# A change to a kernel

A Trainium2 kernel in raw Bass. Each change is traced through the code before it is run; then its result is given, and at the end why.

## The inputs

From the reference program:

~~~python
D_MODEL = 1024
BATCH = 1
SEQ = 256
DEPTH = 2
CHUNK = 64
N_META = 16
D_MIX = D_MODEL
D_POOL = D_MIX // 4
D_CONV = D_MIX // 4
D_RET = D_MIX - D_POOL - D_CONV
POOL_WINDOWS = (2, 4, 8, 16)
N_POOL_GROUPS = len(POOL_WINDOWS)
POOL_GROUP = D_POOL // N_POOL_GROUPS
CONV_WIDTH = 31
RET_HEADS = 4
RET_HEAD_DIM = D_RET // RET_HEADS
ROPE_BASE = 10000.0
D_FF = ((8 * D_MODEL // 3 + 63) // 64) * 64
D_IN = D_POOL + 2 * D_CONV + 4 * D_RET
DEEPNORM_ALPHA = (2.0 * DEPTH) ** 0.25
DEEPNORM_BETA = (8.0 * DEPTH) ** -0.25
LN_EPS = 1e-5
GRID_W = 64
CTX_LEN = 256
EPS = 1e-6
NEG_INF = -1e30
NA_HEADS = 8
NA_HEAD_DIM = 64
NA_WIN_ROWS = 8
NA_WIN_COLS = 16
NA_WIDTH = NA_HEADS * NA_HEAD_DIM
ML_HEADS = 4
ML_HEAD_DIM = 128
ML_WIDTH = ML_HEADS * ML_HEAD_DIM
ML_CHUNK = 128
ML_CONV = 3
ML_GATES = 4 * ML_HEADS
EVEN_IN = 3 * NA_WIDTH + 4 * ML_WIDTH + ML_GATES
EVEN_OUT = NA_WIDTH + ML_WIDTH
MLA_HEADS = 16
MLA_NOPE = 64
MLA_ROPE = 32
MLA_V = 64
MLA_Q_RANK = 256
FFN_CONV = 3
def setup_inputs(seed=0):
    out = dict(first_inputs(seed))
    for name, value in second_inputs(seed + 1).items():
        if name != "x":
            out[name + "_2"] = value
    return out
def setup_inputs(seed=0):
    import zlib
    import numpy as np
    out = dict(_drawn_inputs(seed))
    spreads = {}
    factors = {'pool_scale': 5.704,
     'conv_db': 8.0,
     'conv_ln_g': 5.882,
     'conv_ln_b': 8.0,
     'ret_gn_g': 5.728,
     'ffn_conv_b_2': 4.321,
     'ev_conv_b_2': 8.0,
     'ev_rpb_2': 8.0,
     'od_q_norm_g_2': 8.0,
     'od_kv_norm_g_2': 3.17}
    for name, (base, spread) in spreads.items():
        noise = np.random.default_rng([zlib.crc32(name.encode()), seed]).standard_normal(out[name].shape)
        drawn = base * np.exp(spread * noise) if base else spread * noise
        out[name] = jnp.asarray(drawn.astype(out[name].dtype))
    for name, factor in factors.items():
        out[name] = (out[name] * factor).astype(out[name].dtype)
    return out
~~~

## The kernel

This version passes the check below. Parts that the changes do not touch are left out, as marked.

~~~python
import math
from contextlib import ExitStack
import numpy as np
import concourse.bass as bass
from concourse import mybir
ALU = mybir.AluOpType
ACT = mybir.ActivationFunctionType
AX = mybir.AxisListType
F32 = mybir.dt.float32
F32R = mybir.dt.float32r
P = 128
D = 1024
CT = D // P
META = 16
SEQ = 256
CTX = 256
L1 = META + SEQ
# ... lines 18 to 25 left out
RH = 4
# ... lines 27 to 37 left out
POOL_STEPS = 9
# ... lines 39 to 55 left out
V_LNG, V_LNB, V_PS, V_DW, V_DB, V_CG, V_CB, V_GN = 0, 24, 48, 50, 112, 114, 116, 118
NV = 122
def build(nc, A, out):
    with ExitStack() as ctx:
        def sem(name):
            return ctx.enter_context(nc.semaphore(name))
# ... lines 62 to 78 left out
        VEC = small.put("VEC", [NV])
# ... lines 80 to 84 left out
        MOD = MODF[:, :, :].rearrange("p (l m) g -> p l m g", l=DEPTH)
# ... lines 86 to 89 left out
        EPS5 = small.put("EPS5", [1])
# ... lines 91 to 93 left out
        X = place("X", "X", 0, [CT, L2])
        XL = X[:, :, X0:L2]
        norm = Row("N")
        PL = norm.put("PL", [CT, L1])
        XHI1 = norm.put("XHI1", [CT, L1], F32R)
        SLF = place("N", "SLF", CT * L1, [CT, L1])
        XLO1 = norm.put("XLO1", [CT, L1], F32R)
        SUM1 = norm.put("SUM1", [2, L1])
        MH = norm.put("MH", [L1])
# ... lines 103 to 106 left out
        T1 = place("N", "T1", 0, [2, L1])
        T2 = place("N", "T2", 2 * L1, [2, L1])
# ... lines 109 to 114 left out
        QK = mixg.put("QK", [8, L1])
        SLM = place("G", "SLM", 0, [CT, L1])
        V1 = mixg.put("V1", [3, 512])
        OT = mixg.put("OT", [RH, L1])
        GS = mixg.put("GS", [RH, L1])
        ST = mixg.put("ST", [2, 3, L1])
        OSQ = mixg.put("OSQ", [RH, L1])
        GSTD = mixg.put("GSTD", [L1])
        CSG = mixg.put("CSG", [2, L1])
        CY = mixg.put("CY", [2, L1])
        ACC = mixg.put("ACC", [2, L1])
# ... lines 126 to 130 left out
        IC = mixb.put("IC", [2, L1])
        PW = mixb.put("PW", [2, P])
        PWC = mixb.put("PWC", [4, P])
        XP = mixb.put("XP", [2, 16 + L1])
        YPH = place("B", "YPH", mixb.at, [2, L1], F32R)
        YPL = place("B", "YPL", mixb.at + 2 * L1, [2, L1], F32R)
        PT_ = [mixb.put(f"PT{n}", [2, 16 + L1]) for n in range(4)]
        WN = mixb.put("WN", [2, L1])
        PM = mixb.put("PM", [2, L1])
        CSTD = mixb.put("CSTD", [L1])
# ... lines 141 to 205 left out
        PS = ctx.enter_context(nc.psum_tensor("PS", [P, 8, 512], F32))
# ... lines 207 to 221 left out
        def item(qk, keys, scale, v, rows, o, bias=None):
            return {"qk": qk, "keys": keys, "scale": scale, "v": v, "rows": rows, "out": o, "bias": bias}
        def na_item(h, t):
            q = slice(64 * (h % 2), 64 * (h % 2) + 64)
            keys = CTX if t < 2 else L2
            c = slice(P * (t % 2), P * (t % 2) + P)
# ... lines 228 to 231 left out
        def mla_item(h, t):
            q = slice(64 * (h % 2), 64 * (h % 2) + 64)
            c = slice(t * P, (t + 1) * P)
# ... lines 235 to 249 left out
        def tokens(q):
            return slice(META if q >= 4 else 0, L1)
# ... lines 252 to 260 left out
        w1_high, w1_split, unit1_done, tile_out = sem("w1_high"), sem("w1_split"), sem("unit1_done"), sem("tile_out")
# ... lines 262 to 264 left out
        in_mean, in_centred, in_squared, in_var = sem("in_mean"), sem("in_centred"), sem("in_squared"), sem("in_var")
        half_added, half_mean, half_copied, x_shifted = (sem("half_added"), sem("half_mean"), sem("half_copied"),
                                                         sem("x_shifted"))
        tile_taken, tile_squared, sum_added, square_added = (sem("tile_taken"), sem("tile_squared"), sem("sum_added1"),
                                                             sem("square_added"))
        ln_mean, ln_power, ln_dsq, ln_var = sem("ln_mean"), sem("ln_power"), sem("ln_dsq"), sem("ln_var")
# ... lines 271 to 278 stand in the diff
        xp_copied, pool_step, pooled = sem("xp_copied"), sem("pool_step"), sem("pooled")
        y_high, y_low, gs_done = sem("y_high"), sem("y_low"), sem("gs_done")
        cv_mean, cv_centred, cv_squared, cv_var, cv_std, cv_rstd, cv_normed, cv_silu, pw_done = (
            sem("cv_mean"), sem("cv_centred"), sem("cv_squared"), sem("cv_var"), sem("cv_std"), sem("cv_rstd"),
            sem("cv_normed"), sem("cv_silu"), sem("pw_done"))
        gn_var, gn_std, gn_rstd, gn_spread, gn_z, gn_y = (sem("gn_var"), sem("gn_std"), sem("gn_rstd"),
# ... lines 285 to 347 left out
        earlier = [max((m for m in range(n) if slot_of[m] == slot_of[n]), default=None) for n in range(UNITS)]
# ... lines 349 to 365 left out
        class Steps:
            def __init__(self, eng, s, base=0, total=None):
                self.eng, self.s, self.base, self.n, self.total = eng, s, base, 0, total
            def did(self, ins):
                self.n += 1
                ins.then_inc(self.s, 1)
                return ins
            def wait(self, back=0):
                self.eng.wait_ge(self.s, self.base + (self.n - back))
            def link(self, ins):
                self.did(ins)
                self.wait()
            def end(self):
                assert self.total is None or self.n == self.total, (self.n, self.total)
        def mm(pe, o, w, x, first, last):
            return pe.matmul(o, w, x, start=first, stop=last)
        def bc(t, n):
            return t.rearrange("p (o n) -> p o n", o=1).to_broadcast([P, n, t.shape[-1]])
        block = ctx.enter_context(nc.Block())
        @block.sync
        def _(sp):
            def load_unit(n, src):
# ... lines 388 to 391 left out
                sp.dma_start(RAW[:, slot_of[n], 0:w], src[:, 0:w]).then_inc(w1_loaded[slot_of[n]], 16)
# ... lines 393 to 419 left out
        def _(pool):
# ... lines 421 to 435 left out
            pool.memset(EPS5[:, :], 1e-5).then_inc(start_set, 1)
# ... lines 437 to 439 left out
            def add_halves(q):
                pool.wait_ge(ln_out, 8 * q + 8)
                tk = tokens(q)
                pool.tensor_tensor(SUM1[:, :, tk], XL[:, 0:2, tk], XL[:, 2:4, tk], ALU.add).then_inc(half_added, 1)
                for c in (2, 3):
                    pool.wait_ge(half_added, 3 * q + c - 1)
                    pool.tensor_tensor(SUM1[:, :, tk], SUM1[:, :, tk], XL[:, 2 * c:2 * c + 2, tk], ALU.add)\
                        .then_inc(half_added, 1)
            def shift_x(q):
                pool.wait_ge(half_copied, q + 1)
                tk = tokens(q)
                for c in range(4):
                    pool.tensor_tensor(PL[:, 2 * c:2 * c + 2, tk], XL[:, 2 * c:2 * c + 2, tk], bc(MH[:, tk], 2),
                                       ALU.subtract).then_inc(x_shifted, 1)
            def add_tiles(q):
                tk = tokens(q)
                s = SUM1[:, 0, tk]
                for j in range(1, 7):
# ... lines 458 to 460 left out
                    pool.tensor_tensor(s, PL[:, 0, tk] if j == 1 else s, PL[:, j, tk], ALU.add).then_inc(sum_added, 1)
            def ffn(l, b):
                i, q = 2 * l + b, 3 * l + 2 * b
                add_halves(q)
                for step in range(FFN_STEPS):
# ... lines 466 to 468 left out
                    if step == 6:
                        shift_x(q)
                        if i == 3:
                            pool.wait_ge(x_shifted, 4 * 6)
# ... lines 473 to 478 left out
            def mixer(l):
                q, base = 3 * l + 1, POOL_STEPS * l
                pool.wait_ge(ada_done, 6 * (2 * l + 1))
                for dst, src in ((RC[:, :], A["rope_c"]), (RS[:, :, :], A["rope_s"]), (DT[:, :, :, :], A["decay"]),
                                 (IC[:, :, :], A["inv_count"]), (PW[:, :, :], A["pool_w"][l, :, :, :]),
                                 (PWC[:, :, :], A["conv_pw"][l, :, :, :])):
                    pool.dma_start(dst, src).then_inc(tab1_loaded, 16)
                pool.wait_ge(tile_out, 8 * q)
                pool.memset(CP[:, :, 0:TAPS - 1], 0.0).then_inc(pads_set, 1)
# ... lines 488 to 513 stand in the diff
                        pool.wait_ge(tile_out, 8 * q + 8)
                    ada_load(12 * (2 * l + 1) + h)
            for l in range(DEPTH):
                ffn(l, 0)
                mixer(l)
                ffn(l, 1)
# ... lines 520 to 545 left out
            for odd in range(2):
                pool.wait_ge(pool2_step, QUERY_SET - 2 + odd)
                q = slice(64 * odd, 64 * odd + 64)
# ... lines 549 to 552 left out
            for n in range(2):
                pool.dma_start(BIASES[n][:, :, :, :, :], A["bias"][:, 4 * n:4 * n + 4, :, :, :]).then_inc(tab_loaded, 16)
# ... lines 555 to 575 left out
        def _(pe):
# ... lines 577 to 588 left out
            def two_units_first(n, e):
                tk = tokens(e) if e == 5 else slice(0, L1)
                for z in range(2):
                    pe.wait_ge(w1_split, n + z + 1)
# ... lines 593 to 606 left out
            def unit_tile(n, j, bank, hi, lo, tk=slice(0, L1)):
                for k in range(CT):
                    last = three(PS[:, bank, tk], n, j * CT + k, hi[:, k, tk], lo[:, k, tk], k == 0, k == CT - 1)
                return last
            def unit(n, bank, hi, lo, tk=slice(0, L1)):
                pe.wait_ge(w1_split, n + 1)
# ... lines 613 to 650 left out
            def ffn1(l, b):
# ... lines 652 to 655 left out
                for f in range(2, FT):
                    if f >= 3:
                        pe.wait_ge(gated, FT * i + f - 2)
                    unit(u0 + f, 2 * (f % 3), XHI1, XLO1, tk).then_inc(unit1_done, 1)
# ... lines 660 to 664 left out
                for d in range(DN_EARLY):
                    pe.wait_ge(w1_split, u0 + FT + d + 1)
                    pe.wait_ge(g_low, FT * i + 2 * d + 2)
                    for kk in range(2):
                        k = 2 * d + kk
                        for j in (6, 2, 3, 4, 5, 7, 0, 1):
                            if k == 0 and j == 6:
                                pe.wait_ge(half_copied, q + 1)
# ... lines 673 to 683 left out
                pe.wait_ge(w1_split, u0 + FFN_STEPS)
# ... lines 685 to 698 left out
            def mixer(l):
# ... lines 700 to 702 left out
                unit(u0 + 2, 4, XHI1, XLO1).then_inc(unit1_done, 1)
                pe.wait_ge(conv_in, l + 1)
                unit(u0 + 3, 0, XHI1, XLO1).then_inc(unit1_done, 1)
                mean_half(q)
                unit(u0 + 4, 2, XHI1, XLO1).then_inc(unit1_done, 1)
                pe.wait_ge(rotated, 4 * l + 1)
                unit(u0 + 5, 4, XHI1, XLO1).then_inc(unit1_done, 1)
                def token_major(n, bank):
                    pe.wait_ge(w1_split, n + 1)
                    for t, (c0, w) in enumerate(((0, P), (P, P), (2 * P, META))):
                        o = PS[0:w, bank + t // 2, 256 * (t % 2):256 * (t % 2) + 256]
                        for k in range(CT):
                            wh, wl = (t_[:, n % SLOTS, k * 256:(k + 1) * 256] for t_ in (WHI1, WLO1))
                            xh, xl = (t_[:, k, c0:c0 + w] for t_ in (XHI1, XLO1))
                            mm(pe, o, xh, wh, k == 0, False)
                            mm(pe, o, xh, wl, False, False)
# ... lines 719 to 735 stand in the diff
                    pe.wait_ge(v_centred, 2 * l + h // 2 + 1)
                    if h == 0:
                        pe.wait_ge(ada_taken, 4 * (2 * l + 1))
# ... lines 739 to 747 stand in the diff
                scores(0)
# ... lines 749 to 786 stand in the diff
                        last = mm(pe, PS[:, j, 0:L1], PWC[:, 2 * j + k, :], CY[:, k, :], k == 0, k == 1)
                last.then_inc(pw_done, 1)
                tk = tokens(q)
                def mixed(k):
                    return (YPH[:, k, tk], YPL[:, k, tk]) if k < 2 else (XHI1[:, k, tk], XLO1[:, k, tk])
                def out_blocks(k, tiles):
                    pe.wait_ge(y_low, 8 * l + k + 1)
                    hi, lo = mixed(k)
                    for j in tiles:
                        n = u0 + MIX_OUT0 + j // 2
                        last = three(PS[:, j, tk], n, (j % 2) * CT + k, hi, lo, k == 0,
# ... lines 798 to 800 left out
                for z in range(2):
                    pe.wait_ge(w1_split, u0 + MIX_OUT0 + z + 1)
                pe.wait_ge(gs_done, 2 * l + 2)
                out_blocks(0, (2, 3))
                out_blocks(1, (2, 3))
                pe.wait_ge(y_low, 8 * l + 4)
# ... lines 807 to 816 left out
                for z in range(2, 4):
                    pe.wait_ge(gn_y, 4 * l + 2 * z - 2)
                    pe.wait_ge(w1_split, u0 + MIX_OUT0 + z + 1)
                    for j in range(2):
                        for k in range(CT):
                            hi, lo = mixed(k)
                            last = three(PS[:, 2 * z + j, tk], u0 + MIX_OUT0 + z, j * CT + k, hi, lo, k == 0,
# ... lines 824 to 831 left out
            def split(n):
                pe.wait_ge(w1_split, highs[n])
# ... lines 834 to 962 left out
            def mlstm():
# ... lines 964 to 982 left out
                def values(n):
                    h, t = n // 4, n % 4
                    pe.wait_ge(ml_copied, n + 1)
                    if t == 0 and h >= 1:
                        pe.wait_ge(ml_out, h)
                    for j in range(ML_KEYS[t]):
                        last = mm(pe, PS[:, 7, t * P:(t + 1) * P], VM[:, j, h * P:(h + 1) * P], PTT[n % 2][:, j, :],
                                  j == 0, j == ML_KEYS[t] - 1)
                    last.then_inc(ml_pv, 1)
# ... lines 992 to 1029 left out
            def attend(items, base, probs, turned, banks, between=lambda n: None):
                def scores(n):
                    it = items[n]
                    if n >= len(banks):
                        pe.wait_ge(at_max, base + n - len(banks) + 1)
                        pe.wait_ge(at_exp, base + n - len(banks) + 1)
                    a, b = it["qk"]
                    o = PS[:, banks[n % len(banks)], :]
                    last = mm(pe, o[:, 0:it["keys"]], a, b, True, it["bias"] is None)
                    if it["bias"] is not None:
                        pe.wait_ge(tab_loaded, BIAS_LOADED)
                        last = mm(pe, o[:, CTX:L2], IDN8[:, :], it["bias"], False, True)
                    last.then_inc(at_scores, 1)
# ... lines 1043 to 1050 left out
                def values(n):
                    it = items[n]
                    pe.wait_ge(at_copied, base + n + 1)
                    if base + n >= 2:
                        pe.wait_ge(at_out, base + n - 1)
                    nk = it["keys"] // P
                    for j in range(nk):
                        last = mm(pe, PS[:, 6 + n % 2, 0:P], it["v"](j), turned[n % 2][:, j, :], j == 0, j == nk - 1)
                    last.then_inc(at_pv, 1)
# ... lines 1060 to 1085 left out
            def ffn_both():
# ... lines 1087 to 1097 left out
                def block_k(d, kk, tiles):
                    n, k = FFN0 + FT + d, 2 * d + kk
                    hi, lo = hidden(k)
# ... lines 1101 to 1204 left out
            def ffn_latent():
# ... lines 1206 to 1226 left out
                for d in range(DN_EARLY):
                    split(FFN1 + FT + d)
                    pe.wait_ge(hid_low, FT + 2 * d + 2)
                    for part in ((0, 1, 2, 3, 4, 5), (6,), (7,)) if d == 0 else (range(CT),):
                        if d == 0:
                            pe.wait_ge(conv_taken, conv_at(1, part[-1] + 14))
                        for kk in range(2):
                            k = 2 * d + kk
                            hi, lo = hidden(k, 1)
# ... lines 1236 to 1241 left out
                for j in range(CT):
                    for d in range(DN_EARLY, DN_UNITS):
                        for kk in range(2):
                            hi, lo = hidden(2 * d + kk, 1)
# ... lines 1246 to 1260 left out
        def _(act):
            act.wait_ge(x_loaded, 16 * N_X)
            act.activation(SC[:, :, :], SC[:, :, :], ACT.Silu).then_inc(silu_c, 1)
            def high(n):
                if n >= UNITS:
                    return
                s = slot_of[n]
                act.wait_ge(w1_loaded[s], 16 * loads[n])
                if earlier[n] is not None:
                    r, value = released[earlier[n]]
                    act.wait_ge(r, value)
                w = width(n)
                act.copy(WHI1[:, s, 0:w], RAW[:, s, 0:w]).then_inc(w1_high, 1)
            def norm_out(e, gain, bias):
                tk = tokens(e - 1)
                for k in range(CT):
# ... lines 1277 to 1281 left out
                    act.activation(XL[:, k, tk] if e < 6 else X[:, k, CTX:L2],
                                   PL[:, k, tk], ACT.Identity, scale=gain(k),
                                   bias=bias(k)).then_inc(ln_out, 1)
            def input_norm():
# ... lines 1286 to 1290 left out
                act.activation(RSTD[:, 0:L1], PS[:, 5, 0:L1], ACT.Sqrt, bias=EPS5[:, 0:1]).then_inc(ln_std, 1)
                norm_out(0, lambda k: LNIN[:, 0, k:k + 1], lambda k: LNIN[:, 1, k:k + 1])
            def square_tiles(q, sl, tiles):
                tk = tokens(q)
                for j in tiles:
                    act.wait_ge(tile_taken, 8 * q + j + 1)
                    act.activation(sl[:, j, tk], PL[:, j, tk], ACT.Square).then_inc(tile_squared, 1)
            def norm(q):
# ... lines 1299 to 1302 left out
                act.activation(DSQ[:, tk], PS[:, 5, tk], ACT.Square).then_inc(ln_dsq, 1)
                act.wait_ge(ln_var, q + 1)
                act.activation(RSTD[:, tk], VAR[:, tk], ACT.Sqrt, bias=EPSH[:, 0:1]).then_inc(ln_std, 1)
# ... lines 1306 to 1308 left out
            def copy_half(q):
                tk = tokens(q)
                act.wait_ge(half_mean, q + 1)
                act.copy(MH[:, tk], PS[:, 6, tk]).then_inc(half_copied, 1)
            def ffn1(l, b):
                i, q = 2 * l + b, 3 * l + 2 * b
                u0 = unit_of(l, 2 * b, 0)
                tk = tokens(q) if b else slice(0, L1)
# ... lines 1317 to 1323 left out
                def gate_high(f):
                    act.wait_ge(gated, FT * i + f + 1)
                    r = rows_of(f)
                    act.copy(GHI[r, f, tk], SG[r, f % 2, tk]).then_inc(g_high, 1)
# ... lines 1328 to 1340 left out
                for step in range(FT + 1, FFN_STEPS - 2):
                    high(u0 + step + 2)
                    if i == 3 and step == FT + 4:
                        act.wait_ge(ctx_loaded, 16)
                        act.wait_ge(*released[u0 + FT - 1])
                        for c in range(4):
                            act.activation(SQC[:, 2 * c:2 * c + 2, :], X[:, 2 * c:2 * c + 2, 0:CTX], ACT.Square)\
# ... lines 1348 to 1353 left out
            def mixer(l):
# ... lines 1355 to 1359 left out
                def copy_values(z):
                    done(6 + z)
                    for t in range(3):
                        w = P if t < 2 else META
                        for h in range(2):
                            c = 256 * (t % 2) + P * h
                            last = act.activation(V1[0:w, t, 256 * z + P * h:256 * z + P * h + P],
# ... lines 1367 to 1372 stand in the diff
                    act.activation(OSQ[:, h, :], PS[:, 7, 0:L1], ACT.Square).then_inc(ret_squared, 1)
                high(u0 + 2)
                high(u0 + 3)
                done(1)
                act.activation(CSG[:, :, :], PS[:, 2:4, 0:L1], ACT.Sigmoid).then_inc(conv_gate, 1)
# ... lines 1378 to 1410 stand in the diff
                                   bias=VEC[:, V_CB + t:V_CB + t + 1]).then_inc(cv_silu, 1)
                done(10)
                act.activation(GS[:, 2:4, :], PS[:, 2:4, 0:L1], ACT.Silu).then_inc(gs_done, 1)
                act.wait_ge(gn_var, l + 1)
                act.activation(GSTD[:, :], PS[:, 4, 0:L1], ACT.Sqrt, bias=EPS5[:, 0:1]).then_inc(gn_std, 1)
                act.wait_ge(pw_done, l + 1)
                for t in range(2):
                    act.copy(XHI1[:, 2 + t, :], PS[:, t, 0:L1]).then_inc(y_high, 1)
                for h in range(RH):
                    act.wait_ge(gn_y, 4 * l + h + 1)
                    act.copy(XHI1[:, 4 + h, :], GS[:, h, :]).then_inc(y_high, 1)
# ... lines 1422 to 1437 left out
            def in_square(e, z):
                for c in range(4):
# ... lines 1440 to 1443 left out
                    act.activation(SQ[:, 2 * c:2 * c + 2, HALF[z]], X[:, 2 * c:2 * c + 2, HALF[z]], ACT.Square)\
                        .then_inc(in_sq[z], 1)
            def in_root(e, z, bank):
                act.wait_ge(norm_power[z], in_at(e))
                act.activation(rst(z), PS[:, bank, 0:SEQ], ACT.Sqrt, bias=EPS6[:, 0:1]).then_inc(norm_std[z], 1)
            def in_hi(e, z):
                for k in range(CT):
                    act.wait_ge(in_scaled[z], CT * e + k + 1)
                    act.activation(XB[:, z, 0, k, :], PRE[:, k, HALF[z]], ACT.Identity,
                                   bias=MOD[:, e // 2, 24 * (e % 2) + k, z:z + 1]).then_inc(in_high[z], 1)
            def y_square(m, z, u, src):
                act.wait_ge(y_done[z], 4 * m + u + 1)
                act.activation(SQ[:, 2 * u:2 * u + 2, HALF[z]], src, ACT.Square).then_inc(y_squared[z], 1)
            def y_square_both(m, u):
                act.wait_ge(y_done[1], 4 * m + u + 1)
                act.activation(SQ[:, 2 * u:2 * u + 2, :], PS[:, 2 * u:2 * u + 2, :], ACT.Square)                    .then_inc(y_squared[1], 1)
            def y_root(m, z, bank):
                act.wait_ge(norm_power[z], y_at(m))
                act.activation(rst(z), PS[:, bank, 0:SEQ], ACT.Sqrt, bias=EPS6[:, 0:1]).then_inc(norm_std[z], 1)
# ... lines 1463 to 1466 left out
            def taps(c, n, banks, vec):
                act.wait_ge(*released[n])
                if c >= 2:
                    act.wait_ge(conv_free, c - 1)
                cb, ac = CB[c % 2], AC[c % 2]
                for a in range(2):
                    act.copy(cb[:, a, :, 1:257], two(PS[:, banks + a, :]))
                for a in range(2):
                    last = act.activation(ac[:, a, :, :], two(PS[:, banks + a, :]), ACT.Identity, scale=vec(a, 1),
                                          bias=vec(a, 3))
                last.then_inc(conv_taken, 1)
# ... lines 1478 to 1501 left out
            def hidden_high(i, k):
                act.wait_ge(conv_free, 4 + FT * i + k + 1)
                base = (FFN0, FFN1)[i]
                if k >= 3:
                    act.wait_ge(*released[base + (FT - 1 if k < 3 + CT else FT + (k - CT) // 2)])
                if i == 0:
                    act.copy(hidden(k)[0], two(G[:, k, :])).then_inc(hid_high, 1)
                else:
                    act.copy(hidden(k, 1)[0], G[:, k, HALF[1]]).then_inc(hid_high, 1)
            def even_inputs():
# ... lines 1512 to 1520 left out
                act.copy(WGH[:, :, :], WG[:, :, :]).then_inc(gate_act, 1)
# ... lines 1522 to 1543 left out
                act.activation(GE[:, :, :], GE[:, :, :], ACT.Ln, bias=1.0).then_inc(gate_act, 1)
# ... lines 1545 to 1550 left out
            def mlstm():
# ... lines 1552 to 1563 left out
                def na_take(i):
                    act.wait_ge(na_done, i + 1)
                    src = PS[:, i % 2, :]
# ... lines 1567 to 1761 left out
        def _(v):
            v.memset(MODF[:, :, :], 0.0).then_inc(start_set, 1)
            def rest(n):
                if n >= UNITS:
                    return
                s = slot_of[n]
                v.wait_ge(w1_high, highs[n])
                w = width(n)
                v.tensor_tensor(WLO1[:, s, 0:w], RAW[:, s, 0:w], WHI1[:, s, 0:w].bitcast(F32), ALU.subtract)\
                    .then_inc(w1_split, 1)
# ... lines 1772 to 1783 left out
            def ada_ops(i, step):
                for n in range(96 * i + ADA_FROM[step], 96 * i + ADA_FROM[step + 1]):
# ... lines 1786 to 1793 left out
                    else:
                        v.wait_ge(ada_step, n - 1)
                        v.scalar_tensor_tensor(a, w, c, a, ALU.mult, ALU.add).then_inc(ada_step, 1)
            def ada_take(b, count, done):
                v.wait_ge(ada_done, done)
                v.tensor_tensor(MODF[:, 4 * b:4 * b + 4 * count, :],
                                PS[:, 7, 0:8 * count].rearrange("p (a b) -> p a b", b=2),
                                ADAB[:, 4 * b:4 * b + 4 * count].rearrange("p (a o) -> p a o", o=1)
                                .to_broadcast([P, 4 * count, 2]), ALU.add).then_inc(ada_taken, 1)
            def pair(c, tk):
                return PL[:, 2 * c:2 * c + 2, tk]
            def scale_pair(e, c):
                tk = tokens(e - 1)
                v.tensor_tensor(pair(c, tk), pair(c, tk), bc(RSTD[:, tk], 2), ALU.mult).then_inc(ln_scaled, 1)
# ... lines 1808 to 1812 left out
            def invert(e):
                v.wait_ge(ln_std, e + 1)
                tk = tokens(e - 1)
                v.reciprocal(RSTD[:, tk], RSTD[:, tk]).then_inc(ln_rstd, 1)
                v.wait_ge(ln_rstd, e + 1)
            def input_norm():
                v.wait_ge(in_mean, 1)
                for c in range(4):
                    v.tensor_tensor(pair(c, slice(0, L1)), pair(c, slice(0, L1)), bc(PS[:, 4, 0:L1], 2), ALU.subtract).then_inc(in_centred, 1)
# ... lines 1822 to 1827 left out
            def take_tiles(q, c, sl, first, second):
                tk = tokens(q)
                s = SUM1[:, 1, tk]
                def take(j):
                    if j == 0:
                        v.wait_ge(x_shifted, 4 * q + 4)
# ... lines 1834 to 1836 left out
                def add(j):
# ... lines 1838 to 1840 left out
                    v.tensor_tensor(s, sl[:, 0, tk] if j == 1 else s, sl[:, j, tk], ALU.add).then_inc(square_added, 1)
# ... lines 1842 to 1857 left out
            def norm(q):
                e = q + 1
                tk = tokens(q)
                def centre(c):
                    v.tensor_tensor(pair(c, tk), pair(c, tk), bc(PS[:, 5, tk], 2), ALU.subtract).then_inc(ln_centred, 1)
# ... lines 1863 to 1867 left out
                v.tensor_tensor(VAR[:, tk], PS[:, 6, tk], DSQ[:, tk], ALU.subtract).then_inc(ln_var, 1)
# ... lines 1869 to 1923 left out
            def mixer(l):
                q = 3 * l + 1
                u0 = unit_of(l, 1, 0)
                rot = Steps(v, rot_step, 8 * l, 8)
# ... lines 1928 to 1930 left out
                def taps(a, b):
                    for t in range(a, b):
                        for j in range(2):
                            w = VEC[:, V_DW + 2 * t + j:V_DW + 2 * t + j + 1]
                            if t == 0:
                                ins = v.tensor_scalar(ACC[:, j, :], CP[:, j, 0:L1], w,
                                                      VEC[:, V_DB + j:V_DB + j + 1], ALU.mult, ALU.add)
                            else:
                                v.wait_ge(conv_tap, l * 62 + (2 * t + j - 1))
                                ins = v.scalar_tensor_tensor(ACC[:, j, :], CP[:, j, t:t + L1], w, ACC[:, j, :],
                                                             ALU.mult, ALU.add)
                            ins.then_inc(conv_tap, 1)
                def rotate(n):
                    done(2 + n)
                    bank = (4, 0, 2, 4)[n]
                    if n:
                        v.wait_ge(rotated, 4 * l + n)
                    v.tensor_tensor(T1[:, :, :], PS[:, bank:bank + 2, 0:L1], bc(RC[:, :], 2), ALU.mult)
# ... lines 1949 to 1955 stand in the diff
                        v.wait_ge(ret_out, 4 * l + h - 1)
                    v.tensor_tensor(ST[:, h % 2, 0:2, :], PS[:, 4:6, 0:L1], DT[:, h, 0:2, :], ALU.mult)
                    v.tensor_tensor(ST[0:META, h % 2, 2, :], PS[0:META, 6, 0:L1], DT[0:META, h, 2, :], ALU.mult)\
                        .then_inc(ret_decayed, 1)
                def centre_values(z):
                    v.wait_ge(v_copied, 2 * l + z + 1)
                    v.tensor_scalar(VS[:, z, 0:2, :], VS[:, z, 0:2, :], -1.0 / P, None, ALU.mult)
                    v.tensor_scalar(VS[0:META, z, 2, :], VS[0:META, z, 2, :], -1.0 / P, None, ALU.mult)\
                        .then_inc(v_mean, 1)
                    v.wait_ge(v_mean, 2 * l + z + 1)
                    for t in range(3):
                        w = P if t < 2 else META
                        o = V1[0:w, t, 256 * z:256 * z + 256].rearrange("p (h c) -> p h c", h=2)
# ... lines 1969 to 1974 stand in the diff
                    v.scalar_tensor_tensor(GS[:, h, :], OT[:, h, :], VEC[:, V_GN + h:V_GN + h + 1], GS[:, h, :],
                                           ALU.mult, ALU.mult).then_inc(gn_z, 1)
# ... lines 1977 to 2029 stand in the diff
                v.reciprocal(GSTD[:, :], GSTD[:, :]).then_inc(gn_rstd, 1)
                for t in range(2):
# ... lines 2032 to 2037 stand in the diff
                        v.wait_ge(gn_z, 4 * l + h + 1)
                        v.tensor_tensor(GS[:, h, :], GS[:, h, :], PS[:, 4 + h, 0:L1], ALU.mult).then_inc(gn_y, 1)
                    if h >= 1:
                        v.wait_ge(y_high, 8 * l + 4 + h)
                        v.tensor_tensor(XLO1[:, 3 + h, :], GS[:, h - 1, :], XHI1[:, 3 + h, :].bitcast(F32),
                                        ALU.subtract).then_inc(y_low, 1)
# ... lines 2044 to 2056 left out
            vs = Steps(v, vec_step)
            def rst(z):
                return RSC[:, :] if z == 0 else RSTD[:, CTX:L2]
            def in_recip(e, z):
                v.wait_ge(norm_std[z], in_at(e))
                vs.did(v.reciprocal(rst(z), rst(z)))
            def in_tiles(e, z):
                l, w = e // 2, e % 2
                v.wait_ge(gains_step, 10 * (l + 1))
                vs.wait()
                if e:
                    v.wait_ge(x_ready[z], 4 * e)
                for k in range(CT + 2):
# ... lines 2070 to 2072 left out
                    if k >= 2:
                        j = k - 2
                        v.wait_ge(in_high[z], CT * e + j + 1)
                        v.scalar_tensor_tensor(XB[:, z, 1, j, :], PRE[:, j, HALF[z]], MOD[:, l, 24 * w + j, z:z + 1],
                                               XB[:, z, 0, j, :].bitcast(F32), ALU.add, ALU.subtract)\
                            .then_inc(in_low[z], 1)
            def y_take(m, z, u, src):
                l, w = m // 2, m % 2
                v.wait_ge(y_squared[1 if m == 1 else z], 4 * m + u + 1)
                for a in range(2):
                    last = v.tensor_scalar(PRE[:, 2 * u + a, HALF[z]], src[:, a, :], GOUT[:, l, w, 2 * u + a, z:z + 1],
# ... lines 2084 to 2090 left out
            def post(m, z):
                v.wait_ge(norm_std[z], y_at(m))
                vs.link(v.reciprocal(rst(z), rst(z)))
                for c in range(5):
# ... lines 2095 to 2097 left out
                    if c:
                        q = (slice(0, P), slice(2 * c - 2, 2 * c), HALF[z])
                        vs.wait(1 if c < 4 else 0)
                        v.tensor_tensor(X[q], X[q], PRE[q], ALU.add).then_inc(x_ready[z], 1)
# ... lines 2102 to 2105 left out
            def side(c, vec, z=None):
# ... lines 2107 to 2114 left out
                vs.wait(1)
                vs.did(tap(1, 2))
                vs.wait(1)
# ... lines 2118 to 2131 left out
            def hidden_low(i, k):
                v.wait_ge(hid_high, FT * i + k + 1)
                if i == 0:
                    hi, lo = hidden(k)
                    v.tensor_tensor(lo, two(G[:, k, :]), hi.bitcast(F32), ALU.subtract).then_inc(hid_low, 1)
                else:
                    hi, lo = hidden(k, 1)
                    v.tensor_tensor(lo, G[:, k, HALF[1]], hi.bitcast(F32), ALU.subtract).then_inc(hid_low, 1)
            def even_inputs():
# ... lines 2141 to 2151 left out
                v.tensor_tensor(WGL[:, :, :], WG[:, :, :], WGH[:, :, :].bitcast(F32), ALU.subtract).then_inc(gate_step, 1)
# ... lines 2153 to 2164 left out
                v.tensor_tensor(GT[:, :, :], PS[:, 4, 0:64].rearrange("p (a b) -> p a b", a=4), bc(GBIAS[:, :], 4),
                                ALU.add).then_inc(gate_step, 1)
# ... lines 2167 to 2173 left out
                v.tensor_tensor(LS[:, :, :], LS[:, :, :], GE[:, :, :], ALU.subtract).then_inc(gate_step, 1)
# ... lines 2175 to 2177 left out
                v.tensor_tensor(GR[0:4, :, :], FR[0:4, :, :], PS[0:4, 4:6, :], ALU.add).then_inc(gate_step, 1)
# ... lines 2179 to 2182 left out
            def mlstm():
                def args(n):
# ... lines 2185 to 2187 left out
                    vs.wait()
# ... lines 2189 to 2250 left out
            def attend(items, base, probs, banks, between):
                def top(n):
# ... lines 2253 to 2255 left out
                    src = PS[:, banks[n % len(banks)], 0:w]
# ... lines 2257 to 2419 left out
def shape_tables():
# ... lines 2421 to 2427 left out
    decay = np.zeros((P, RH, 3, L1))
# ... lines 2429 to 2462 left out
def lay_out(i):
# ... lines 2464 to 2504 left out
    def taps(w, b, lead):
        t = columns(cat([w, b[None]], 0)).transpose(0, 2, 1)
        return t if lead is None else t.reshape(P, 2, -1, 4).transpose(0, 2, 1, 3)
# ... lines 2508 to 2542 left out
~~~

## The check

Each version is built for the chip and then run in the instruction-level simulator with its race detector on. The run must end, and the outputs must be finite and agree with the reference within bounds. A version can fail by a data race, a semaphore race, a deadlock, NaN or inf, wrong values, a read of memory that it has not written, or a refusal by the build. The simulator fills memory that was never written with NaN and refuses most reads of bytes that still belong to an earlier tile.

## Change 1, to the kernel above

~~~diff
--- before.py
+++ after.py
@@ -271,8 +271,8 @@
         ln_centred, ln_std, ln_rstd, ln_scaled = sem("ln_centred"), sem("ln_std"), sem("ln_rstd"), sem("ln_scaled")
         x1_high, ln_out, x1_split = sem("x1_high"), sem("ln_out"), sem("x1_split")
         tab1_loaded, pads_set = sem("tab1_loaded"), sem("pads_set")
-        conv_gate, conv_in, conv_tap, rot_step, rotated = (sem("conv_gate"), sem("conv_in"), sem("conv_tap"),
-                                                           sem("rot_step"), sem("rotated"))
+        conv_gate, conv_in, conv_tap, rot_step, rot_sum, rotated = (sem("conv_gate"), sem("conv_in"), sem("conv_tap"),
+                                                           sem("rot_step"), sem("rot_sum"), sem("rotated"))
         v_copied, v_mean, v_centred = sem("v_copied"), sem("v_mean"), sem("v_centred")
         ret_scores, ret_decayed, ret_out, ret_squared = (sem("ret_scores"), sem("ret_decayed"), sem("ret_out"),
                                                          sem("ret_squared"))
@@ -488,26 +488,9 @@
                 pool.memset(XP[:, :, 0:16], 0.0).then_inc(pads_set, 1)
                 for t in PT_:
                     pool.memset(t[:, :, 0:16], 0.0).then_inc(pads_set, 1)
+                pool.memset(V1[:, 2, :], 0.0).then_inc(pads_set, 1)
+                pool.memset(ST[:, :, 2, :], 0.0).then_inc(pads_set, 1)
                 add_halves(q)
-                pool.wait_ge(rotated, 4 * l + 4)
-                shift_x(q)
-                pool.wait_ge(xp_copied, l + 1)
-                pool.wait_ge(pads_set, 6 * (l + 1))
-                pool.wait_ge(tab1_loaded, 16 * 6 * (l + 1))
-                st = Steps(pool, pool_step, base, POOL_STEPS)
-                src, n = XP, 16 + L1
-                for j in range(4):
-                    w = 1 << j
-                    lo = 2 * w - 1
-                    st.link(pool.tensor_tensor(PT_[j][:, :, lo:n], src[:, :, lo:n], src[:, :, lo - w:n - w], ALU.add))
-                    src = PT_[j]
-                for j in range(4):
-                    q64 = slice(64 * (j % 2), 64 * (j % 2) + 64)
-                    st.did(pool.tensor_tensor(WN[q64, j // 2, :], PT_[j][q64, j // 2, 16:n], IC[q64, j // 2, :],
-                                              ALU.mult))
-                st.wait()
-                st.did(pool.tensor_tensor(PM[:, :, :], WN[:, :, :], XP[:, :, 16:n], ALU.subtract))
-                st.end()
                 add_tiles(q)
                 for h in range(ADA_RING):
                     if h == 2:
@@ -719,17 +702,14 @@
                             last = mm(pe, o, xl, wh, False, k == CT - 1)
                     last.then_inc(unit1_done, 1)
                 def scores(h):
+                    pe.wait_ge(rotated, 4 * l + 3 + h // 2)
                     if h == 0:
-                        pe.wait_ge(rotated, 4 * l + 4)
                         pe.wait_ge(half_copied, q + 1)
                     else:
                         pe.wait_ge(ret_decayed, 4 * l + h)
-                    q64 = slice(64 * (h % 2), 64 * (h % 2) + 64)
                     for jt in range(3):
                         w = P if jt < 2 else META
-                        for a in range(2):
-                            last = mm(pe, PS[0:w, 4 + jt, 0:L1], QK[q64, 4 + 2 * (h // 2) + a, jt * P:jt * P + w],
-                                      QK[q64, 2 * (h // 2) + a, :], a == 0, a == 1)
+                        last = mm(pe, PS[0:w, 4 + jt, 0:L1], QK[:, 4 + h, jt * P:jt * P + w], QK[:, h, :], True, True)
                     last.then_inc(ret_scores, 1)
                 def values(h):
                     pe.wait_ge(ret_decayed, 4 * l + h + 1)
@@ -739,9 +719,8 @@
                     else:
                         pe.wait_ge(ret_squared, 4 * l + h)
                     for jt in range(3):
-                        w = P if jt < 2 else META
-                        last = mm(pe, PS[:, 7, 0:L1], V1[0:w, jt, h * P:(h + 1) * P], ST[0:w, h % 2, jt, :],
-                                  jt == 0, jt == 2)
+                        last = mm(pe, PS[:, 7, 0:L1], V1[:, jt, h * P:(h + 1) * P], ST[:, h % 2, jt, :], jt == 0,
+                                  jt == 2)
                     last.then_inc(ret_out, 1)
                 pe.wait_ge(rotated, 4 * l + 2)
                 token_major(u0 + 6, 0)
@@ -749,38 +728,40 @@
                 pe.wait_ge(rotated, 4 * l + 3)
                 token_major(u0 + 7, 2)
                 scores(1)
+                values(0)
                 pe.wait_ge(v_copied, 2 * l + 1)
                 unit(u0 + 8, 0, XHI1, XLO1).then_inc(unit1_done, 1)
-                values(0)
                 scores(2)
                 values(1)
                 pe.wait_ge(v_copied, 2 * l + 2)
                 unit(u0 + 9, 2, XHI1, XLO1).then_inc(unit1_done, 1)
-                pe.wait_ge(pool_step, POOL_STEPS * (l + 1))
+                pe.wait_ge(conv_tap, 62 * (l + 1))
                 pe.wait_ge(xp_copied, l + 1)
-                for t in range(2):
-                    last = mm(pe, PS[:, t, 0:L1], PW[:, t, :], PM[:, t, :], True, True)
-                last.then_inc(pooled, 1)
-                scores(3)
-                values(2)
-                pe.wait_ge(conv_tap, 62 * (l + 1))
-                pe.wait_ge(y_low, 8 * l + 2)
                 for t in range(2):
                     last = mm(pe, PS[:, 0, 0:L1], ONES[:, 1, :], ACC[:, t, :], t == 0, t == 1)
                 last.then_inc(cv_mean, 1)
-                pe.wait_ge(w1_split, u0 + 11)
-                pe.wait_ge(gs_done, 2 * l + 1)
-                unit_tile(u0 + 10, 0, 2, XHI1, XLO1)
+                scores(3)
+                values(2)
                 pe.wait_ge(cv_squared, l + 1)
                 for t in range(2):
                     last = mm(pe, PS[:, 1, 0:L1], ONES[:, 1, :], CSG[:, t, :], t == 0, t == 1)
                 last.then_inc(cv_var, 1)
+                pe.wait_ge(w1_split, u0 + 11)
+                pe.wait_ge(gs_done, 2 * l + 1)
+                unit_tile(u0 + 10, 0, 2, XHI1, XLO1)
                 values(3)
+                pe.wait_ge(pool_step, POOL_STEPS * (l + 1))
+                pe.wait_ge(cv_centred, l + 1)
+                pe.wait_ge(cv_std, l + 1)
+                for t in range(2):
+                    last = mm(pe, PS[:, t, 0:L1], PW[:, t, :], PM[:, t, :], True, True)
+                last.then_inc(pooled, 1)
                 unit_tile(u0 + 10, 1, 3, XHI1, XLO1).then_inc(unit1_done, 1)
                 pe.wait_ge(ret_squared, 4 * l + 4)
                 for h in range(RH):
                     last = mm(pe, PS[32 * h:32 * h + 32, 4, 0:L1], ONES[:, 2, 0:32], OSQ[:, h, :], True, True)
                 last.then_inc(gn_var, 1)
+                pe.wait_ge(y_low, 8 * l + 2)
                 pe.wait_ge(cv_silu, 2 * l + 2)
                 for j in range(2):
                     for k in range(2):
@@ -1367,6 +1348,12 @@
                                                   PS[0:w, 2 * z + t // 2, c:c + P], ACT.Identity,
                                                   accum_out=VS[0:w, z, t, h:h + 1])
                     last.then_inc(v_copied, 1)
+                def place_rotated(n):
+                    act.wait_ge(rot_sum, 4 * l + n + 1)
+                    for h in range(2):
+                        for a in range(2):
+                            last = act.copy(QK[64 * a:64 * a + 64, 2 * n + h, :], T1[64 * h:64 * h + 64, a, :])
+                    last.then_inc(rotated, 1)
                 def copy_head(h):
                     act.wait_ge(ret_out, 4 * l + h + 1)
                     act.copy(OT[:, h, :], PS[:, 7, 0:L1])
@@ -1378,33 +1365,37 @@
                 high(u0 + 4)
                 high(u0 + 5)
                 high(u0 + 6)
+                place_rotated(0)
                 copy_half(q)
                 high(u0 + 7)
+                place_rotated(1)
                 high(u0 + 8)
+                place_rotated(2)
                 high(u0 + 9)
+                place_rotated(3)
+                act.wait_ge(pads_set, 8 * (l + 1))
                 copy_values(0)
                 high(u0 + 10)
                 copy_values(1)
+                copy_head(0)
                 high(u0 + 11)
                 done(8)
-                act.wait_ge(pads_set, 6 * (l + 1))
                 act.copy(XP[:, :, 16:16 + L1], PS[:, 0:2, 0:L1]).then_inc(xp_copied, 1)
-                copy_head(0)
+                copy_head(1)
                 high(u0 + 12)
-                copy_head(1)
                 done(9)
                 act.activation(GS[:, 0:2, :], PS[:, 2:4, 0:L1], ACT.Silu).then_inc(gs_done, 1)
+                act.wait_ge(cv_centred, l + 1)
+                act.activation(CSG[:, :, :], ACC[:, :, :], ACT.Square).then_inc(cv_squared, 1)
+                copy_head(2)
+                act.wait_ge(cv_var, l + 1)
+                act.activation(CSTD[:, :], PS[:, 1, 0:L1], ACT.Sqrt, bias=EPS5[:, 0:1]).then_inc(cv_std, 1)
+                high(u0 + 13)
+                copy_head(3)
                 act.wait_ge(pooled, l + 1)
                 for t in range(2):
                     act.activation(YPH[:, t, :], PS[:, t, 0:L1], ACT.Identity, scale=VEC[:, V_PS + t:V_PS + t + 1])\
                         .then_inc(y_high, 1)
-                high(u0 + 13)
-                copy_head(2)
-                act.wait_ge(cv_centred, l + 1)
-                act.activation(CSG[:, :, :], ACC[:, :, :], ACT.Square).then_inc(cv_squared, 1)
-                act.wait_ge(cv_var, l + 1)
-                act.activation(CSTD[:, :], PS[:, 1, 0:L1], ACT.Sqrt, bias=EPS5[:, 0:1]).then_inc(cv_std, 1)
-                copy_head(3)
                 act.wait_ge(cv_normed, l + 1)
                 for t in range(2):
                     act.activation(CY[:, t, :], ACC[:, t, :], ACT.Silu, scale=VEC[:, V_CG + t:V_CG + t + 1],
@@ -1949,7 +1940,7 @@
                     rot.did(v.tensor_tensor(T2[:, 0, :], PS[:, bank + 1, 0:L1], RS[:, 0, :], ALU.mult))
                     rot.did(v.tensor_tensor(T2[:, 1, :], PS[:, bank, 0:L1], RS[:, 1, :], ALU.mult))
                     rot.wait()
-                    v.tensor_tensor(QK[:, 2 * n:2 * n + 2, :], T1[:, :, :], T2[:, :, :], ALU.add).then_inc(rotated, 1)
+                    v.tensor_tensor(T1[:, :, :], T1[:, :, :], T2[:, :, :], ALU.add).then_inc(rot_sum, 1)
                 def decay(h):
                     v.wait_ge(ret_scores, 4 * l + h + 1)
                     if h >= 2:
@@ -1969,6 +1960,30 @@
                         m = VS[0:w, z, t, :].rearrange("p (h o) -> p h o", o=1).to_broadcast([w, 2, P])
                         last = v.tensor_tensor(o, o, m, ALU.add)
                     last.then_inc(v_centred, 1)
+                def shift(c):
+                    tk = tokens(q)
+                    v.wait_ge(half_copied, q + 1)
+                    v.wait_ge(rotated, 4 * l + 4)
+                    v.tensor_tensor(pair(c, tk), XL[:, 2 * c:2 * c + 2, tk], bc(MH[:, tk], 2), ALU.subtract)\
+                        .then_inc(x_shifted, 1)
+                def pool_windows():
+                    v.wait_ge(xp_copied, l + 1)
+                    v.wait_ge(pads_set, 8 * (l + 1))
+                    v.wait_ge(tab1_loaded, 16 * 6 * (l + 1))
+                    st = Steps(v, pool_step, POOL_STEPS * l, POOL_STEPS)
+                    src, n = XP, 16 + L1
+                    for j in range(4):
+                        w = 1 << j
+                        lo = 2 * w - 1
+                        st.link(v.tensor_tensor(PT_[j][:, :, lo:n], src[:, :, lo:n], src[:, :, lo - w:n - w], ALU.add))
+                        src = PT_[j]
+                    for j in range(4):
+                        q64 = slice(64 * (j % 2), 64 * (j % 2) + 64)
+                        st.did(v.tensor_tensor(WN[q64, j // 2, :], PT_[j][q64, j // 2, 16:n], IC[q64, j // 2, :],
+                                               ALU.mult))
+                    st.wait()
+                    st.did(v.tensor_tensor(PM[:, :, :], WN[:, :, :], XP[:, :, 16:n], ALU.subtract))
+                    st.end()
                 def head_gain(h):
                     v.wait_ge(ret_squared, 4 * l + h + 1)
                     v.wait_ge(gs_done, 2 * l + h // 2 + 1)
@@ -1977,53 +1992,56 @@
                 rest(u0 + 2)
                 rest(u0 + 3)
                 v.wait_ge(conv_gate, l + 1)
-                v.wait_ge(pads_set, 6 * (l + 1))
+                v.wait_ge(pads_set, 8 * (l + 1))
                 v.tensor_tensor(CP[:, :, TAPS - 1:TAPS - 1 + L1], PS[:, 0:2, 0:L1], CSG[:, :, :], ALU.mult)\
                     .then_inc(conv_in, 1)
+                v.wait_ge(conv_in, l + 1)
+                taps(0, 4)
                 rest(u0 + 4)
-                v.wait_ge(conv_in, l + 1)
-                taps(0, 2)
                 v.wait_ge(tab1_loaded, 16 * 6 * (l + 1))
                 rotate(0)
                 rest(u0 + 5)
-                taps(2, 4)
+                taps(4, 6)
                 rotate(1)
                 rest(u0 + 6)
-                taps(4, 5)
+                taps(6, 7)
                 rotate(2)
                 rest(u0 + 7)
-                taps(5, 7)
+                taps(7, 9)
                 rotate(3)
-                rest(u0 + 8)
-                rest(u0 + 9)
-                taps(7, 14)
+                taps(9, 16)
                 decay(0)
                 centre_values(0)
-                taps(14, 21)
-                rest(u0 + 10)
+                rest(u0 + 8)
+                taps(16, 24)
+                decay(1)
                 centre_values(1)
-                decay(1)
-                rest(u0 + 11)
-                taps(21, 28)
+                rest(u0 + 9)
+                taps(24, 28)
+                pool_windows()
                 decay(2)
                 taps(28, 31)
+                rest(u0 + 10)
+                v.wait_ge(cv_mean, l + 1)
+                v.wait_ge(conv_tap, 62 * (l + 1))
+                v.tensor_tensor(ACC[:, :, :], ACC[:, :, :], bc(PS[:, 0, 0:L1], 2), ALU.subtract).then_inc(cv_centred, 1)
+                decay(3)
+                rest(u0 + 11)
+                v.wait_ge(cv_std, l + 1)
+                v.reciprocal(CSTD[:, :], CSTD[:, :]).then_inc(cv_rstd, 1)
+                v.wait_ge(cv_rstd, l + 1)
+                v.wait_ge(cv_squared, l + 1)
+                v.tensor_tensor(ACC[:, :, :], ACC[:, :, :], bc(CSTD[:, :], 2), ALU.mult).then_inc(cv_normed, 1)
                 rest(u0 + 12)
                 for t in range(2):
                     v.wait_ge(y_high, 8 * l + t + 1)
                     v.scalar_tensor_tensor(YPL[:, t, :], PS[:, t, 0:L1], VEC[:, V_PS + t:V_PS + t + 1],
                                            YPH[:, t, :].bitcast(F32), ALU.mult, ALU.subtract).then_inc(y_low, 1)
-                decay(3)
-                v.wait_ge(cv_mean, l + 1)
-                v.wait_ge(conv_tap, 62 * (l + 1))
-                v.tensor_tensor(ACC[:, :, :], ACC[:, :, :], bc(PS[:, 0, 0:L1], 2), ALU.subtract).then_inc(cv_centred, 1)
                 head_gain(0)
                 head_gain(1)
                 rest(u0 + 13)
-                v.wait_ge(cv_std, l + 1)
-                v.reciprocal(CSTD[:, :], CSTD[:, :]).then_inc(cv_rstd, 1)
-                v.wait_ge(cv_rstd, l + 1)
-                v.wait_ge(cv_squared, l + 1)
-                v.tensor_tensor(ACC[:, :, :], ACC[:, :, :], bc(CSTD[:, :], 2), ALU.mult).then_inc(cv_normed, 1)
+                shift(0)
+                shift(1)
                 head_gain(2)
                 head_gain(3)
                 v.wait_ge(gn_std, l + 1)
@@ -2032,6 +2050,8 @@
                     v.wait_ge(y_high, 8 * l + 3 + t)
                     v.tensor_tensor(XLO1[:, 2 + t, :], PS[:, t, 0:L1], XHI1[:, 2 + t, :].bitcast(F32), ALU.subtract)\
                         .then_inc(y_low, 1)
+                shift(2)
+                shift(3)
                 for h in range(RH + 1):
                     if h < RH:
                         v.wait_ge(gn_spread, 4 * l + h + 1)
~~~

### Trace

1. The diff, hunk by hunk.
   - Semaphores: `rot_sum` is added.
   - Pool: two memsets (`V1[:, 2, :]`, `ST[:, :, 2, :]`) take `pads_set` from 6 to 8 per layer. The window sums and `shift_x(q)` leave this queue, along with their waits on `rotated`, `xp_copied`, `pads_set` and `tab1_loaded`.
   - PE `scores(h)`: the wait becomes `rotated >= 4*l + 3 + h // 2`, with one K=128 matmul per key tile into banks 4 to 6. `values(h)`: the third key tile uses all 128 rows, into bank 7.
   - PE order: `values(0)`, `pooled`, `cv_mean`, `cv_var` and the wait on `y_low` move (banks 0, 1 and 7).
   - ACT: `place_rotated(n)` copies T1 into QK and increments `rotated`. The head copies, YPH, CSG and CSTD are reordered.
   - DVE: `rotate` ends in T1 with `rot_sum`. `shift` and `pool_windows` are new here, and taps, decays and rests are rescheduled.

2. Pads. Per layer the increments are CP 1, XP 1, PT_ 4, V1 1 and ST 1, which makes 8. The waits in ACT, in `pool_windows` and before CP all read `8 * (l + 1)`. Could the V1 memset overwrite copied values? ACT waits for all 8 before `copy_values(0)`, and that routine writes only `0:META` of tile 2. ST rows from META up are never written by `decay`, so they stay zero for each layer. `decay(0)` follows the DVE's own wait on `pads_set` placed before CP. The K=128 third tile therefore reads zeros from row META up.

3. QK layout. `place_rotated(n)` writes `QK[64a:64a+64, 2n+h]` from `T1[64h:64h+64, a]`. For n=0, QK[:,0] holds head 0 with halves a=0 and a=1 stacked, and QK[:,1] holds head 1. n=1 gives heads 2 and 3; n=2 and n=3 give keys in slots 4 to 7. `scores(h)` reads slots h and 4+h, so the contraction sums the same 128 products as the old pair of K=64 matmuls. The copies are SBUF to SBUF, starting at partitions 0 and 64. The layout agrees.

4. T1 reuse. `rotate(n)` for n>0 waits for `rotated >= 4l+n`, and that increment comes from ACT's last copy of trip n-1. ScalarE's queue is strict FIFO, so the three earlier copies precede it. T1 = T1 + T2 follows `rot.wait()`, which covers T2. The product into T1 is written by the line above `rot.did`; the old code also used `rot` with 8 steps per layer, so 2 per trip, and the T1 product precedes them in DVE order. `place_rotated(n)` waits for `rot_sum >= 4l+n+1`, and DVE increments it once per trip. That count holds.

5. Are the key data present when `scores` starts? For l=0, `scores(0)` waits for 3: trips 0, 1 and 2 are placed, so q0 and k0 exist. `scores(1)` also waits for 3 and reads slots 1 and 5, written in trips 0 and 2. `scores(2)` and `scores(3)` wait for 4 and read slots 2, 3, 6 and 7. The operand side is covered.

6. Is the output side covered? The removed `rotated >= 4*l + 4` also protected PSUM. In `rotate`, `bank = (4, 0, 2, 4)[n]`, so trip 3 reads banks 4 and 5: `PS[:, bank:bank+2, 0:L1]`, `PS[:, bank + 1, 0:L1]` and `PS[:, bank, 0:L1]`. Those banks hold the result of `unit(u0 + 5, 4, XHI1, XLO1)`. `scores(0)` writes `PS[0:w, 4 + jt, 0:L1]`, starting with bank 4, then 5, then 6.

   The PE queue with l=0 is: `unit(u0+5, 4)`, wait for `rotated >= 2`, `token_major(u0+6, 0)`, `scores(0)`, then wait for `rotated >= 3`, then `token_major(u0+7, 2)`. Inside `scores(0)` the waits are `rotated >= 3` and `half_copied >= q+1`. The value 3 is reached when ACT ends `place_rotated(2)`. On DVE after trip 2 come `rest(u0+7)`, `taps(7, 9)` and `rotate(3)`. That last itself waits for `rotated >= 3`, the very value that releases PE.

7. Could another wait order the reads of trip 3 before those matmuls?
   - `half_copied` comes from ACT `copy_half(q)`, which stands between `place_rotated(0)` and `place_rotated(1)`, well before trip 3.
   - `token_major(u0+6)` waits only for `w1_split` up to that unit, from `rest(u0+6)`, which precedes `rotate(2)`.
   - `done(5)` inside `rotate(3)` orders PE's unit u0+5 before DVE, the other direction.
   - No line lies hidden between `token_major(u0 + 6, 0)`, `scores(0)` and the next wait.

   Nothing orders them. PE can overwrite banks 4 and 5 with `start=True` while DVE reads them or before it does. The Trainium skill's PSUM page says that a TensorE write and a VectorE read on the same bank and quadrant at once is a collision, and that such accesses need a semaphore. The damage would include wrong rotated keys for heads 2 and 3.

8. Does a deadlock come earlier? Up to this point ACT needs `rot_sum` 1 to 3, which DVE gives after `done(2..4)`. PE issues those units before its wait for `rotated >= 4l+1`. `high(u0+7)` and `high(u0+8)` depend on slot releases whose table is left out; the units they could plausibly need precede on PE. No printed cycle precedes `scores(0)`.

9. Later places, briefly.
   - `values(0)` before `unit(u0+8)`: it needs `decay(0)` and, in lines left out, possibly `v_centred`. DVE does both before `rest(u0+8)`, so no cycle.
   - `scores(2)` needs `decay(1)`, which DVE runs before `rest(u0+9)`. `pool_windows` needs `xp_copied`, which ACT gives after `copy_head(0)` and `done(8)`; that holds.
   - `cv_mean` overwrites bank 0 after `xp_copied`, closed by `pe.wait_ge(xp_copied, l + 1)`. `pooled` overwrites banks 0 and 1 after `cv_centred` and `cv_std`, their last readers.
   - `pw_done` matmuls overwrite the pooled banks after `y_low >= 8l+2`, so the YPL reads are done.
   - `shift` writes PL over T1 and T2 only after `rotated >= 4l+4`, and `rot_sum` of trip 3 precedes that.

10. Weighing. The only fault found is the missing order between `rotate(3)` reading banks 4 and 5 and `scores(0)` writing them. It occurs in the first mixer, on every run, since both sides are released by the same semaphore value and DVE has two taps and a `rest` ahead of its reads. Wrong values would follow too, but the race detector should meet the unordered pair first. The forecast is a data race on PSUM bank 4.

Verdict before the run: it fails with a data race (chance of passing: 3 in 100).

### Result

The version failed with a data race.

~~~text
PsumBankConflict: PSUM bank conflict (core 0): PE WRITE(PS) and the earlier DVE READ(PS) both use PSUM bank 4, partitions 0-31, and nothing orders them: the earlier instruction is DVE instruction #269 and engine PE is only synchronized with DVE instructions through #261.
Prior Instruction I-20172 : DVE TensorTensor out=[dt.float32@T2_77_set+272:[[544, 128], [1, 272]]] in=[dt.float32@PS_set+2048:[[4096, 128], [1, 272]], dt.float32@RS_97_set+272:[[544, 128], [1, 272]]] op=AluOpType.mult  update:S[rot_step]++1
Current Instruction I-3185 :  PE Matmult wait:S[half_copied]>=2 out=[dt.float32@PS_set+2048:[[4096, 128], [1, 272]]] in=[dt.float32@QK_83_set:[[2176, 128], [1, 272]], dt.float32@QK_83_set+1088:[[2176, 128], [1, 128]]] start_tensor_calc=True stop_tensor_calc=True tile_size=(128, 128) tile_position=(0, 0) 
~~~

## Trying a fix

Step 6 found this fault: `rotate(3)`'s second `T2` product, DVE #269, may still read bank 4 when `scores(0)` overwrites it; PE is synchronized only through #261. The repair must order those reads first; `rot_sum` of trip 3 does, without adding ACT's copies to the wait.

~~~diff
--- before.py
+++ after.py
@@ -705,4 +705,5 @@
                     pe.wait_ge(rotated, 4 * l + 3 + h // 2)
                     if h == 0:
+                        pe.wait_ge(rot_sum, 4 * l + 4)
                         pe.wait_ge(half_copied, q + 1)
                     else:
~~~

The fourth `rot_sum` of a layer follows every PSUM read of `rotate(3)`, so banks 4 and 5 are free when `scores(0)` starts. DVE reaches it needing only `done(5)`, `rest(u0 + 7)` and `rotated` at 3, none of which needs `scores(0)` by the printed order, so a deadlock is unlikely. The later bank reuses on PE look ordered. What remains is a fault in the rescheduled tail or in left-out lines. Chance of passing: 82 in 100.

The patched version passed the check.

The pass confirms that the wait on `rot_sum` at `4 * l + 4` closes the fault in the simulator; the patched version was not run on a chip. It cures the fault and gives up the overlap of `scores(0)`, and of the PE work queued behind it, with `rotate(3)`; `place_rotated(3)` may still run beside `scores(0)`. The forecast's "needing only" omits waits on DVE's own `conv_tap` and `rot_step`, and its deadlock argument rests partly on the left-out slot table.

## Why change 1 failed

The rule comes from the message and from the Trainium skill's PSUM page: a TensorE write and a VectorE read in one bank and quadrant need a semaphore between them. Before the change, `pe.wait_ge(rotated, 4 * l + 4)` gave it, since DVE's sum of trip 3 followed these reads. A chip could raise `PSUM_COLLISION`, or rotate scores instead of keys for heads 2 and 3; not run.

The trace in hindsight. Steps 6 and 7 decided it. One remark in step 9 is false: the wait on `v_centred` does not stand in lines left out, since `values` prints it as `pe.wait_ge(v_centred, 2 * l + h // 2 + 1)`. The order that the step derives from it holds. Step 4's two `rot_step` increments per trip agree with `Steps(v, rot_step, 8 * l, 8)`. Step 8 rests on the left-out slot table, and step 9 does not name the printed wait on `ada_taken` in `values(0)`, whose increment is printed in `ada_take` while the calls of `ada_take` are left out; the pass of the patched version settles in the simulator that neither hides a deadlock. Step 10 goes too far with "Wrong values would follow too": the message names the DVE read as the earlier access, so in the simulator's run that read came before the write, and wrong values were possible but not certain. The `rest` and the taps that it cites stand before `rotate(3)`'s own wait, so they need not delay the reads past PE's release. The pads, the QK layout and the moved bank 0 and 1 work of steps 2, 3 and 9 also stand in the patched version.

To carry over. When a wait on a "result ready" semaphore is lowered, moved or removed to start a consumer earlier, list the PSUM banks and quadrants that the consumer accesses and check that the remaining waits, directly or through a chain, still order it after every earlier access to them by another engine.
